# A change to a kernel

A Trainium2 kernel in Tile. Each change is traced through the code before it is run; then its result is given, and at the end why.

## The inputs

From the reference program:

~~~python
D_MODEL = 1024
BATCH = 1
SEQ = 128
DEPTH = 1
DEC_BATCH = 1
DEC_SEQ = 512
PAST_LEN = 128
GRID_W = 64
NA_HEADS = 8
HEAD_DIM = 64
NA_WIDTH = NA_HEADS * HEAD_DIM
WIN_R = 8
WIN_C = 16
ROPE_BASE = 10000.0
DN_HEADS = 8
DN_DK = 64
DN_DV = 64
DN_QK_WIDTH = DN_HEADS * DN_DK
DN_V_WIDTH = DN_HEADS * DN_DV
DN_CONV_CH = 2 * DN_QK_WIDTH + DN_V_WIDTH
CONV_W = 5
CHUNK = 64
D_FF = 4 * D_MODEL
N_MOD = 6
EPS = 1e-6
NEG_INF = -1e30
IN_SIZES = (NA_WIDTH, NA_WIDTH, NA_WIDTH, DN_CONV_CH, 2 * DN_HEADS, 2 * DN_HEADS, DN_V_WIDTH, D_MODEL, D_MODEL)
IN_COLS = 3 * NA_WIDTH + DN_CONV_CH + 4 * DN_HEADS + DN_V_WIDTH + 2 * D_MODEL
kernel_name = 'neighbourhood_deltanet_flow_step'
_drawn_inputs = setup_inputs
def setup_inputs(seed: int = 0) -> dict:
    key = jax.random.key(seed)
    ks = jax.random.split(key, 24)
    f32 = jnp.float32
    def nrm(k, shape, s):
        return jax.random.normal(k, shape, f32) * s
    dt = jnp.exp(jax.random.uniform(ks[16], (DEPTH, 2, DN_HEADS), f32, math.log(1e-3), math.log(1e-1)))
    return {
        'x_prompt': nrm(ks[0], (BATCH, SEQ, D_MODEL), 1.0),
        'x_sample': nrm(ks[1], (DEC_BATCH, DEC_SEQ, D_MODEL), 1.0),
        'c': nrm(ks[2], (DEC_BATCH, D_MODEL), 1.0),
        'cache_na_k': nrm(ks[3], (DEC_BATCH, DEPTH, NA_HEADS, PAST_LEN, HEAD_DIM), 1.0),
        'cache_na_v': nrm(ks[4], (DEC_BATCH, DEPTH, NA_HEADS, PAST_LEN, HEAD_DIM), 1.0),
        'state_delta': nrm(ks[5], (DEC_BATCH, DEPTH, 2, DN_HEADS, DN_DK, DN_DV), DN_DK ** -0.5),
        'c_ctx': nrm(ks[6], (D_MODEL,), 1.0),
        'w_ada': nrm(ks[7], (DEPTH, D_MODEL, N_MOD * D_MODEL), 0.5 * D_MODEL ** -0.5),
        'b_ada': nrm(ks[8], (DEPTH, N_MOD * D_MODEL), 0.02),
        'norm_pre1': 1.0 + nrm(ks[9], (DEPTH, D_MODEL), 0.05),
        'norm_post1': 1.0 + nrm(ks[10], (DEPTH, D_MODEL), 0.05),
        'norm_pre2': 1.0 + nrm(ks[11], (DEPTH, D_MODEL), 0.05),
        'norm_post2': 1.0 + nrm(ks[12], (DEPTH, D_MODEL), 0.05),
        'w_in': nrm(ks[13], (DEPTH, D_MODEL, IN_COLS), D_MODEL ** -0.5),
        'conv_w': nrm(ks[14], (DEPTH, CONV_W, DN_CONV_CH), CONV_W ** -0.5),
        'a_log': jnp.log(jax.random.uniform(ks[15], (DEPTH, 2, DN_HEADS), f32, 1.0, 16.0)),
        'dt_bias': dt + jnp.log(-jnp.expm1(-dt)),
        'dn_norm': 1.0 + nrm(ks[17], (DEPTH, DN_DV), 0.05),
        'na_rpb': nrm(ks[18], (DEPTH, NA_HEADS, 2 * WIN_R - 1, 2 * WIN_C - 1), 0.02),
        'w_ao': nrm(ks[19], (DEPTH, NA_WIDTH, D_MODEL), NA_WIDTH ** -0.5),
        'w_do': nrm(ks[20], (DEPTH, DN_V_WIDTH, D_MODEL), DN_V_WIDTH ** -0.5),
        'w_out': nrm(ks[21], (DEPTH, D_MODEL, D_MODEL), D_MODEL ** -0.5),
        'w_ff1': nrm(ks[22], (DEPTH, D_MODEL, D_FF), D_MODEL ** -0.5),
        'w_ff2': nrm(ks[23], (DEPTH, D_FF, D_MODEL), D_FF ** -0.5),
    }
def setup_inputs(seed=0):
    import zlib
    import numpy as np
    out = dict(_drawn_inputs(seed))
    spreads = {}
    factors = {'norm_post1': 3.523,
     'norm_pre2': 3.638,
     'norm_post2': 4.072,
     'dn_norm': 3.936,
     'na_rpb': 200.0,
     'cache_na_k': 2.699}
    for name, (base, spread) in spreads.items():
        noise = np.random.default_rng([zlib.crc32(name.encode()), seed]).standard_normal(out[name].shape)
        drawn = base * np.exp(spread * noise) if base else spread * noise
        out[name] = __import__('jax').numpy.asarray(drawn.astype(out[name].dtype))
    for name, factor in factors.items():
        out[name] = (out[name] * factor).astype(out[name].dtype)
    return out
~~~

## The kernel

This version passes the check below. Parts that the changes do not touch are left out, as marked.

~~~python
from contextlib import ExitStack
import numpy as np
import concourse.bass as bass
import concourse.tile as tile
from concourse import mybir
from concourse._compat import with_exitstack
F32 = mybir.dt.float32
F32R = mybir.dt.float32r
BF16 = mybir.dt.bfloat16
I32 = mybir.dt.int32
AF = mybir.ActivationFunctionType
ALU = mybir.AluOpType
AX = mybir.AxisListType
PSUM = bass.MemoryType.PSUM
P = 128
D = 1024
KT = 8
T = 640
HP = 4
EPS = 1e-6
NEG = -1e30
TILES = [(0, 128), (128, 128), (256, 128), (384, 128), (512, 128)]
HALVES = [(0, 320), (320, 320)]
FILL = ("qv", "vqmqmqmqmqmqmqmgmgagagagagagagaggagggggg")
PAIRS = [(0, 0), (1, 4), (2, 3), (3, 2), (4, 1)]
_CW = {}
# ... lines 27 to 29 left out
    same = (p[:, None] // 64) == (p[None, :] // 64)
# ... lines 31 to 65 left out
_CONST = _const_arrays()
def _rope_tables():
# ... lines 68 to 72 left out
    for half, pp in ((0, pos // 64), (1, pos % 64)):
# ... lines 74 to 79 left out
    return np.concatenate([np.tile(cos, (2, 1)), np.tile(sin, (2, 1))], 1).astype(np.float32)
@with_exitstack
def body(ctx: ExitStack, tc: tile.TileContext, I, O, dbg=None):
    nc = tc.nc
    dbg = dbg or {}
    V, S, G, PE = nc.vector, nc.scalar, nc.gpsimd, nc.tensor
    def dump(name, ap):
        if name in dbg:
            nc.sync.dma_start(dbg[name], ap)
    cpool = ctx.enter_context(tc.tile_pool(name="cpool", bufs=1))
    wpool = ctx.enter_context(tc.tile_pool(name="wpool", bufs=4))
    pp = ctx.enter_context(tc.tile_pool(name="pp", bufs=2, space=PSUM))
    def ps_mm():
        return pp.tile([P, 512], F32, tag="mm", name="ps_mm", bufs=2)
    def ps_tp():
        return pp.tile([P, 512], F32, tag="tp", name="ps_tp", bufs=2)
    def ps_tb():
        return pp.tile([P, 512], F32, tag="tb", name="ps_tb", bufs=1)
    tcnt = [0]
    def ps_t3():
        tcnt[0] += 1
        return ps_tp() if tcnt[0] % 3 else ps_tb()
    def ps_st(i):
        return pp.tile([P, 512], F32, tag=f"st{i}", name=f"ps_st{i}", bufs=1)
    cst = [cpool.tile([P, _CONST[0].shape[1]], F32, tag="cst", name="cst"), None]
    nc.scalar.dma_start(cst[0], I["consts0"])
    def C(n):
        i, o, w = _CW[n]
        return cst[i][:, o : o + w]
    ident = C("ident")
    idb = cpool.tile([P, 128], BF16, tag="idb", name="idb")
    V.tensor_copy(idb, ident)
    negb = cpool.tile([P, 3, 64], BF16, tag="negb", name="negb")
# ... lines 113 to 115 left out
    def newton_rsqrt(pool, x, n, tag, post=1.0):
        y = pool.tile([P, n], F32, tag=tag + "y", name=tag + "y")
        t = pool.tile([P, n], F32, tag=tag + "t", name=tag + "t")
        i = pool.tile([P, n], I32, tag=tag + "i", name=tag + "i")
        V.tensor_scalar(i, x.bitcast(I32), 1, None, op0=ALU.logical_shift_right)
        V.tensor_scalar(y.bitcast(I32), i, -1.0, float(0x5F3759DF), op0=ALU.mult, op1=ALU.add)
        for it in range(3):
            V.scalar_tensor_tensor(t, y, -0.5, y, op0=ALU.mult, op1=ALU.mult)
            V.tensor_tensor(t, t, x, op=ALU.mult)
            V.scalar_tensor_tensor(y, t, 1.5, y, op0=ALU.add, op1=ALU.mult)
        if post != 1.0:
            V.tensor_scalar(y, y, post, None, op0=ALU.mult)
        return y
# ... lines 129 to 132 left out
    def load_raw(src, pool=None, tag="raw"):
        if raw3[0] and tag == "raw":
            raw3[1] += 1
            if raw3[1] % 3 == 0:
                pool, tag = (raw3[0], 1), "raw3"
        pool = pool or (rawp if tag == "raw" else (wpool, 4))
        raw = pool[0].tile([P, 1024], F32, tag=tag, name="raw", bufs=pool[1])
        with tc.issue_after(behind[0]) if behind else ExitStack():
            lastd[0] = nc.sync.dma_start(raw, src).ins
        return raw
    def split(raw, kt, n, pool=None, eng=V):
        pool = pool or wpool
        hi = pool.tile([P, 1024], F32R, tag="whi", name="whi")
        lo = pool.tile([P, 1024], F32R, tag="wlo", name="wlo")
        S.copy(hi, raw)
        eng.tensor_tensor(lo, raw, hi.bitcast(F32), op=ALU.subtract)
        return [x.rearrange("p (k n) -> p k n", k=kt) for x in (hi, lo)]
    def load_w(src, kt, n, pool=None, eng=V):
        return split(load_raw(src), kt, n, pool, eng)
    def load_tok(src, n, pool=None):
        kt = 1024 // n
        res = []
        for i in range(src.shape[-1] // 1024):
            hi, lo = load_w(src[:, i * 1024 : i * 1024 + 1024], kt, n, pool)
            res += [(hi[:, j], lo[:, j]) for j in range(kt)]
        return res
    def mm3(out, pairs):
        n = len(pairs)
        for i, (ah, al, bh, bl) in enumerate(pairs):
            PE.matmul(out, ah, bh, start=(i == 0), stop=False)
            PE.matmul(out, ah, bl, start=False, stop=False)
            PE.matmul(out, al, bh, start=False, stop=(i == n - 1))
    csl = cpool.tile([P, KT, 32], F32, tag="csl", name="csl")
    b_ada = cpool.tile([P, 48], F32, tag="b_ada", name="b_ada")
    npre = cpool.tile([P, 16], F32, tag="npre", name="npre")
    mod1 = cpool.tile([P, 2, 8, 2], F32, tag="mod1", name="mod1")
    mod2 = cpool.tile([P, 2, 8, 2], F32, tag="mod2", name="mod2")
    g_d = tc.dram_tile([2, 2, D], F32, name="g_d")
    with tc.tile_pool(name="small0", bufs=1) as sp0:
        c2 = sp0.tile([P, 16], F32, tag="c2", name="c2")
# ... lines 173 to 175 left out
        th0 = sp0.tile([P, 16], F32, tag="th0", name="th0")
# ... lines 177 to 180 left out
    def ada_rows(c, pool):
        raws = [load_raw(I["w_ada"][c, :, i * 1024 : i * 1024 + 1024]).rearrange("p (k n) -> p k n", k=4) for i in range(2)]
        return ada_mul(raws, pool)
    def ada_mul(raws, pool):
        ps = ps_mm()
        for k in range(KT):
            g = k % 4
            PE.matmul(ps[32 * g : 32 * g + 32, :256], csl[:, k, :], raws[k // 4][:, g, :],
                      start=(k < 4), stop=(k >= 4), tile_position=(0, 32 * g))
        rows = pool.tile([P, 256], F32, tag="gth", name="adarow", bufs=3)
        S.copy(rows, ps[:, :256])
        return rows
    def ada_cols(rows, kk, dst, bcol, nsel, pool):
        pc = ps_mm()
        for i in range(2):
            PE.matmul(pc[:, 2 * i : 2 * i + 2], rows[:, i * 128 : i * 128 + 128], C("sel"), start=True, stop=True)
        V.tensor_scalar(dst[:, 0, kk], pc[:, 0:2], b_ada[:, bcol + kk : bcol + kk + 1], None, op0=ALU.add)
        t = pool.tile([P, 2], F32, tag="adat", name="adat", bufs=2)
        V.tensor_scalar(t, pc[:, 2:4], b_ada[:, bcol + 8 + kk : bcol + 9 + kk], 1.0, op0=ALU.add, op1=ALU.add)
        V.tensor_scalar(dst[:, 1, kk], t, npre[:, nsel * 8 + kk : nsel * 8 + kk + 1], None, op0=ALU.mult)
    def ada_gate(rows, which, j, pool, gb, gn):
        pc = ps_mm()
        PE.matmul(pc[:2, :256], C("sel"), rows, start=True, stop=True)
        V.tensor_tensor(gb, gb, pc[:2, :256], op=ALU.add)
        V.tensor_tensor(gb, gb, gn, op=ALU.mult)
        nc.sync.dma_start(g_d[which, :, j * 256 : j * 256 + 256], gb)
    def gate_bcast(which, pool):
        gB = pool.tile([P, 2, D], F32, tag="gB", name="gB", bufs=1)
        for r in range(2):
            nc.scalar.dma_start(gB[:, r], g_d[which, r : r + 1, :].to_broadcast([P, D]))
        return gB
    hctx = ExitStack()
    hpool = hctx.enter_context(tc.tile_pool(name="hpool", bufs=1))
    hhi = hpool.tile([P, KT, T], F32R, tag="hhi", name="hhi")
    hlo = hpool.tile([P, KT, T], F32R, tag="hlo", name="hlo")
    gctx = ExitStack()
    gp = gctx.enter_context(tc.tile_pool(name="gp", bufs=3, side="right", reuse_waits="tile"))
    rctx = ExitStack()
    tk = rctx.enter_context(tc.tile_pool(name="tk", bufs=1))
    ba = tk.tile([P, 5, 32], F32, tag="ba", name="ba")
    kqS = tk.tile([P, 2, HP, 644], F32, tag="kqS", name="kqS")
    kt = tk.tile([P, 5, 512], F32, tag="kt", name="kt")
    xa = [tk.tile([P, 2, 640], F32, tag=f"xa{i}", name=f"xa{i}") for i in range(2)]
    beta = tk.tile([P, 5, 16], F32, tag="beta", name="beta")
    E4 = tk.tile([P, 4, 5, 8], F32, tag="E4", name="E4")
    bp = tk.tile([P, 5, 16], F32, tag="bp", name="bp")
    EgS = tk.tile([P, 10, 2, 4], F32, tag="EgS", name="EgS")
    SX = tk.tile([P, 10, 5, 8], F32, tag="SX", name="SX")
    rq2 = tk.tile([P, 10, 8], F32, tag="rq2", name="rq2")
    z_d = tc.dram_tile([P, 5, 512], F32, name="z_d")
# ... lines 231 to 236 left out
    cv = cvx.enter_context(tc.tile_pool(name="cv", bufs=1, side="right", reuse_waits="tile"))
    rawp[:] = [cv, 4]
    n1 = _CW["rl"][1]
    cst[1] = cv.tile([P, n1], F32, tag="cst1", name="cst1")
    dnw = cv.tile([P, 512], F32, tag="dnw", name="dnw")
    ab = cv.tile([P, 64], F32, tag="ab", name="ab")
    cw = cv.tile([P, 60], F32, tag="cw", name="cw")
    with tc.tile_pool(name="xp", bufs=1, side="right") as xp:
# ... lines 245 to 249 left out
        with tc.manual_schedule(engines={mybir.EngineType.SP}):
# ... lines 251 to 253 left out
            ss = xp.tile([P, 5, 2], F32, tag="ss", name="ss")
            for a, b in ((0, 2), (2, 4), (4, 5)):
                for t in range(a, b):
                    for i in range(2):
                        sq = xp.tile([P, 512], F32, tag="xsq", name="xsq", bufs=2)
                        S.activation(sq, xh[i][:, t], AF.Square, accum_out=ss[:, t, i : i + 1])
                ms = xp.tile([P, 2], F32, tag="ms", name="ms", bufs=2)[:, : b - a]
# ... lines 261 to 277 left out
            AHEAD = 2
            for kk in range(KT + AHEAD):
# ... lines 280 to 289 left out
                hf = xp.tile([P, T], F32, tag="sq", name="hf", bufs=3)
                for r, sl in ((0, slice(0, 128)), (1, slice(128, 640))):
                    S.activation(hhi[:, k, sl], xT[k][:, sl], AF.Identity,
                                 scale=mod1[:, 1, k, r : r + 1], bias=mod1[:, 0, k, r : r + 1])
                    V.tensor_scalar(hf[:, sl], xT[k][:, sl], mod1[:, 1, k, r : r + 1], mod1[:, 0, k, r : r + 1],
                                    op0=ALU.mult, op1=ALU.add)
                V.tensor_tensor(hlo[:, k], hf, hhi[:, k].bitcast(F32), op=ALU.subtract)
                for t in range(5):
# ... lines 298 to 301 left out
                    PE.matmul(zps[t], al, bh, start=False, stop=(k == KT - 1))
            nc.sync.dma_start(cst[1], I["consts1"][:, :n1])
            nc.sync.dma_start(dnw, I["dn_norm_b"])
            nc.sync.dma_start(ab[:, 0:32], I["a_dt"])
            nc.sync.dma_start(cw, I["conv_c"])
    dump("hhi", hhi.bitcast(F32))
    dump("hlo", hlo.bitcast(F32))
    def tok_pairs(t, w):
        a, n = TILES[t]
        return [(hhi[:, k, a : a + n], hlo[:, k, a : a + n], *w[k]) for k in range(KT)]
    def feat_pairs(whi, wlo, half):
        a, w = HALVES[half]
        return [(whi[:, k], wlo[:, k], hhi[:, k, a : a + w], hlo[:, k, a : a + w]) for k in range(KT)]
    TS = [0] + [132 + 128 * t for t in range(4)]
    rawp[:] = [cv, 4]
    behind.append(lastd[0])
    for t in range(5):
        ps = zps[t]
        zz = cv.tile([P, 512], F32, tag="zz", name="zz", bufs=2)
        zt = cv.tile([P, 512], F32, tag="zt", name="zt", bufs=2)
        S.activation(zt, ps, AF.Tanh, scale=0.5)
        V.scalar_tensor_tensor(zz, zt, 1.0, ps, op0=ALU.add, op1=ALU.mult)
        G.tensor_tensor(zz, zz, dnw, op=ALU.mult)
        nc.scalar.dma_start(z_d[:, t], zz)
    wba = cv.tile([P, KT, 32], F32, tag="wba", name="wba")
    with tc.issue_after(lastd[0]):
        nc.sync.dma_start(wba, I["w_ba"])
    baT = cv.tile([P, T], F32, tag="baT", name="baT")
    for half in range(2):
# ... lines 331 to 345 left out
    t1 = cv.tile([P, 5, 16], F32, tag="t1", name="t1")
    t2 = cv.tile([P, 5, 16], F32, tag="t2", name="t2")
    t3 = cv.tile([P, 5, 16], F32, tag="t3", name="t3")
# ... lines 349 to 359 left out
    po = cv.tile([P, 5, 16], F32, tag="po", name="po")
# ... lines 361 to 366 left out
    gg = cv.tile([P, 5, 16], F32, tag="gg", name="gg")
# ... lines 368 to 387 left out
    for d, m in enumerate(("m_le", "m_ge")):
# ... lines 389 to 394 left out
        for i in range(3):
# ... lines 396 to 402 left out
            for par in range(2):
                nc.sync.dma_start(ai_d[5 * d : 5 * d + 5, i, par].rearrange("m h t -> h m t"), pos[:, :, 64 * par : 64 * par + 64])
            nc.sync.dma_start(aj_d[5 * d : 5 * d + 5, i].rearrange("m h t -> h m t"), neg)
    rls = tk.tile([P, 2, 640], F32R, tag="xa0", name="rls")
    rls = [rls[0:32, d] for d in range(2)]
# ... lines 408 to 410 left out
    cb = cbx.enter_context(tc.tile_pool(name="cb", bufs=1, side="right", reuse_waits="tile"))
    SF, SB = [cb.tile([P, 5, 5, 8], F32, tag=n, name=n) for n in ("SF", "SB")]
# ... lines 413 to 415 left out
    vsc = cb.tile([P, 2, 5, 8], F32, tag="vsc", name="vsc")
    cvb = [cb.tile([P, 648], F32, tag=f"cvb{i}", name=f"cvb{i}") for i in range(2)]
# ... lines 418 to 421 left out
    ss = cb.tile([P, 5, 8], F32, tag="ss", name="ss")
    vT = cb.tile([P, HP, 644], F32, tag="vT", name="vT")
    o, _ = _CW["h0"][1:]
    halves2 = cst[1][:, o + 127 : o + 129]
    for x in range(3):
        sT = (kqS[:, 1], kqS[:, 0], vT)[x]
        pss = ps_tb() if x == 0 else None
        for hp in range(HP):
# ... lines 430 to 438 left out
            y = cb.tile([P, 644], F32, tag="y", name="y", bufs=2)
# ... lines 440 to 443 left out
            ty = cb.tile([P, 644], F32, tag="ty", name="ty", bufs=1)
            S.activation(ty, y, AF.Tanh, scale=0.5)
            V.scalar_tensor_tensor(sT[:, hp], ty, 1.0, y, op0=ALU.add, op1=ALU.mult)
            if x == 0:
                s2 = cb.tile([P, 644], F32, tag="s2", name="s2", bufs=2)
# ... lines 449 to 451 left out
        for t in range(5) if x else ():
# ... lines 453 to 455 left out
            if x == 2:
                for d in range(2):
                    vs = cb.tile([P, 644], F32, tag=("s2", "y")[d], name="vs", bufs=2)[:, :512]
# ... lines 459 to 461 left out
            else:
                S.copy(kt[:, t], ps)
                s2 = cb.tile([P, 644], F32, tag="s2", name="s2", bufs=2)[:, :512]
                S.activation(s2, ps, AF.Square)
                V.tensor_reduce(ss[:, t], s2.rearrange("p (h d) -> p h d", h=8), axis=AX.X, op=ALU.add)
        if x < 2:
            s4 = cb.tile([P, 40], F32, tag="s4", name="s4")
            V.tensor_scalar(s4, ss.rearrange("p t h -> p (t h)") if x else pss[:, :40], 4 * EPS, None, op0=ALU.add)
            rs = newton_rsqrt(cb, s4, 40, "l2", post=(0.0625 if x == 0 else 1.0)).rearrange("p (t h) -> p t h", t=5)
            if x == 0:
                for y in (SF, SB):
                    G.tensor_copy(y[:, :, 4], rs)
                continue
            bb = bp.rearrange("p t (e h) -> p e t h", e=2)
            for d in range(2):
                G.tensor_tensor(bb[:, d], beta[:, :, 8 * d : 8 * d + 8], rs, op=ALU.mult)
            V.tensor_scalar(vsc[:, 1], bb[:, 1], 0.5, None, op0=ALU.mult)
            V.scalar_tensor_tensor(vsc[:, 0], s4.rearrange("p (t h) -> p t h", t=5), 0.5, rs, op0=ALU.mult, op1=ALU.mult)
            for d in range(2):
                G.tensor_tensor(bb[:, d], bb[:, d], rs, op=ALU.mult)
            G.tensor_copy(SF[:, :, 0], bb[:, 0])
            G.tensor_tensor(SF[:, :, 1], bb[:, 0], E4[:, 1], op=ALU.mult)
            G.tensor_tensor(SB[:, :, 2], bb[:, 1], E4[:, 2], op=ALU.mult)
            for par in range(2):
                sl = slice(64 * par, 64 * par + 64)
                G.tensor_copy(SX[sl, par : par + 9 : 2], SF[sl])
                G.tensor_copy(SX[sl, 1 - par], SB[sl, 0])
                G.tensor_copy(SX[sl, 3 - par : 10 - par : 2][:, ::-1], SB[sl, 1:5])
            V.scalar_tensor_tensor(rq2, SX[:, :, 4], 4.0 / 64, SX[:, :, 4], op0=ALU.mult, op1=ALU.mult)
    cbx.close()
# ... lines 492 to 497 left out
    dp = dpx.enter_context(tc.tile_pool(name="dp", bufs=1, side="right", reuse_waits="tile"))
    dn = dctx.enter_context(tc.tile_pool(name="dn", bufs=1, reuse_waits="tile"))
    rawp[:] = [gp, 2]
    kx = tk.tile([P, 2, 640], F32, tag="xa1", name="kx")
    KQb = [[dn.tile([P, 512], F32, tag=f"KQ{d}{i}", name=f"KQ{d}{i}") for d in range(2)] for i in range(2)]
    KQb.append([kx.rearrange("p a c -> p (a c)")[:, 512 * d : 512 * d + 512] for d in range(2)])
    YZb = [[dn.tile([P, 512], F32, tag=f"YZ{d}{i}", name=f"YZ{d}{i}") for i in range(2)] for d in range(2)]
# ... lines 505 to 507 left out
    def bch(ap):
        return ap.unsqueeze(2).to_broadcast([P, 8, 64])
    def h8(ap):
        return ap.rearrange("p (h d) -> p h d", h=8)
    def tmp(name):
        return dp.tile([P, 512], F32, tag="tmp", name=name, bufs=2)
    def transpose4(src, out, ps=None):
        ps = ps_tp() if ps is None else ps
        for hp in range(HP):
            PE.transpose(ps[:, hp * 128 : hp * 128 + 128], src[:, hp * 128 : hp * 128 + 128], ident)
        S.copy(out.rearrange("p a b -> p (a b)"), ps)
    def decay(rl, neg, ps, scale=1.0):
        PE.matmul(ps, rl[0:30, 0:128], rl[0:30, 128:640], start=True, stop=False)
        PE.matmul(h8(ps), idb, negb[:, neg].unsqueeze(1).to_broadcast([P, 8, 64]), start=False, stop=True)
        Dm = tmp("Dm")
        S.activation(Dm, ps, AF.Exp, scale=scale)
        return Dm
    def hq_view(ap):
        return ap.rearrange("p (a q d) -> p q a d", a=4, q=2)
    HS = [slice(0, 64), slice(64, 128)]
    def grams(m):
        res = [ps_tp().rearrange("p (i a d) -> p i a d", i=2, a=4) for hq in range(2)]
        for hp in range(HP):
            for par in range(2):
                a = TS[m] + 64 * par
                for hq, hs in enumerate(HS):
                    PE.matmul(res[hq][HS[par], :, hp], kqS[hs, 0, hp, a : a + 64], kqS[hs, :, hp, a : a + 64], start=True, stop=True)
        return res
    QD = [slice(32 * i, 32 * i + 32) for i in range(4)]
    seen = set()
    gr_d = tc.dram_tile([4, P, 1024], F32, name="gr_d")
    def prep(mf, mb, buf):
        U = dp.tile([P, 2, 512], F32, tag="U", name="U", bufs=2)
        KQD = [KQb[buf % 3][d] for d in range(2)]
# ... lines 542 to 547 left out
        gst = [dp.tile([P, 2, 2, 4, 64], F32, tag="gst", name="gst", bufs=2) for d in range(2)]
        for d, m in ((0, mf), (1, mb)):
            if m in seen:
                nc.sync.dma_start(gst[d].rearrange("p q i a d -> p (q i a d)"), gr_d[m - 1])
        yield
        def times(out, i, D, d):
            for hq in range(2):
                V.tensor_tensor(hq_view(out)[:, hq], gr[hq][:, i], hq_view(D)[:, hq], op=ALU.mult)
        for d, m in ((0, mf), (1, mb)):
# ... lines 557 to 559 left out
            DB = tmp("DB")
# ... lines 561 to 566 left out
            if gr is None or mf != mb:
                if known:
                    gr = [gst[d][:, hq] for hq in range(2)]
                else:
                    gr = grams(m)
                    if mf != mb:
                        for hq in range(2):
                            S.copy(gst[d][:, hq], gr[hq])
                        nc.sync.dma_start(gr_d[m - 1], gst[d].rearrange("p q i a d -> p (q i a d)"))
            def rest(d=d, Dm=Dm, DB=DB):
                times(U[:, d], 0, DB, d)
                times(KQD[d], 1, Dm, d)
                if d == 1:
                    elims.append(eliminate(U, pr))
            later(0, "post", rest)
            yield
        flat = lambda t: t.rearrange("p u c -> p (u c)")
        Yp, Zp = pr["Yp"], pr["Zp"]
        pg_ = ps_tb()
# ... lines 586 to 591 left out
        Gm = dp.tile([P, 16, 32], F32, tag="Gm", name="Gm")
# ... lines 593 to 600 left out
        Zp = dp.tile([P, 16, 32], F32, tag="Zq", name="Zq")
# ... lines 602 to 610 left out
        Gm = dp.tile([P, 16, 32], F32, tag="Gm", name="Gm")
# ... lines 612 to 632 left out
    def eliminate(U, pr):
        U5 = U.rearrange("p d (h b c) -> p b (d h) c", h=8, b=4)
        Ud = dp.tile([P, 16, 16], F32, tag="Ud", name="Ud")
# ... lines 636 to 639 left out
        Y = dp.tile([P, 16, 16], F32, tag="Yd", name="Yd")
        V.tensor_copy(Y, C("i16").unsqueeze(2).to_broadcast([P, 16, 16]))
        yield
        for q in range(15, 0, -1):
            w = 16 - q
            tq = dp.tile([P, 16, 16], F32, tag="tq", name="tq")
# ... lines 646 to 650 left out
        pr["Yp"] = Yp = dp.tile([P, 16, 32], F32, tag="Yp", name="Yp", bufs=2)
        pr["Zp"] = Zp = dp.tile([P, 16, 32], F32, tag="Zp", name="Zp")
# ... lines 653 to 656 left out
    def halves(si, m):
        a = si % 2
        return [(slice(64 * a, 64 * a + 64), m[0]), (slice(64 - 64 * a, 128 - 64 * a), m[1])]
    def rhs(si, m):
        r = dn.tile([P, 512], F32, tag="r", name="r", bufs=2)
        for d, (sl, mm) in enumerate(halves(si, m)):
            nc.sync.dma_start(r[sl], vs_d[d, mm, sl])
        return r
    def step(si, n, r, st, first, last=False):
        m = PAIRS[n]
        St = st[0]
        hv = halves(si, m)
        ts = [h[0] for h in hv]
        fx = [SX[:, si, i] for i in range(5)]
        def bhq(f, hq):
            return f[:, hq::2].unsqueeze(2).to_broadcast([P, 4, 64])
        if St is not None:
# ... lines 674 to 680 left out
            qS = dn.tile([P, 512], F32, tag="qS", name="qS", bufs=1)
            for h in range(8):
                hold[1] = S.activation(qS[:, 64 * h : 64 * h + 64], ps[h % 2][:, 1, h // 2], AF.Copy, scale=fx[3][:, h : h + 1]).ins
            kS = dn.tile([P, 512], F32, tag="kS", name="kS", bufs=1)
# ... lines 685 to 687 left out
        ot = dn.tile([P, 512], F32, tag="ot", name="ot", bufs=2)
        if not first:
            for sl, mm in hv:
                nc.sync.dma_start(ot[sl], o_d[mm, sl])
        if St is not None:
            yield
# ... lines 694 to 699 left out
        if not last:
            vd = dn.tile([P, 512], F32, tag="vd", name="vd", bufs=1)
            V.tensor_tensor(h8(vd), h8(pv), bch(fx[1]), op=ALU.mult)
        vn = dn.tile([P, 512], F32, tag="vn", name="vn", bufs=1)
        V.tensor_tensor(h8(vn), h8(pv), bch(fx[0]), op=ALU.mult)
        if not last:
            Sn = dn.tile([P, 2, HP, 64], F32, tag="S", name="S", bufs=2)
# ... lines 707 to 737 left out
        if first:
            for sl, mm in hv:
                later(0, "end", lambda mm=mm, sl=sl: nc.sync.dma_start(o_d[mm, sl], ot[sl]))
        else:
            finish_o(ot, hv, fx[4], rq2[:, si])
    def finish_o(ot, hv, rq, rq2):
        zt = dn.tile([P, 512], F32, tag="fzt", name="fzt")
        for sl, mm in hv:
            nc.sync.dma_start(zt[sl], z_d[sl, mm])
        def squares():
            fz = dn.tile([P, 512], F32, tag="kS", name="fz")
            S.activation(fz, ot, AF.Square)
            later(0, "end", lambda: norms(fz))
        def norms(fz):
            s8 = dn.tile([P, 8], F32, tag="fs8", name="fs8", bufs=2)
            V.tensor_reduce(s8, h8(fz), axis=AX.X, op=ALU.add)
            V.tensor_tensor(s8, s8, rq2, op=ALU.mult)
            V.tensor_scalar(s8, s8, EPS, None, op0=ALU.add)
            rs = newton_rsqrt(dn, s8, 8, "fo")
            V.tensor_tensor(rs, rs, rq, op=ALU.mult)
            later(1, "end", lambda: product(rs))
        def product(rs):
            V.tensor_tensor(h8(zt), h8(zt), bch(rs), op=ALU.mult)
            V.tensor_tensor(ot, ot, zt, op=ALU.mult)
            later(1, "mid", turned)
        def turned():
            oT = dn.tile([P, HP, 128], F32, tag="fzt", name="oT")
            transpose4(ot, oT, ps_tb())
            later(0, "end", lambda: store(oT))
        def store(oT):
            for sl, mm in hv:
                a = TILES[mm][0]
                nc.sync.dma_start(od_d[:, :, a + sl.start : a + sl.stop].rearrange("a p t -> p a t"), oT[:, :, sl])
        later(1, "mid", squares)
    class Unit:
        def __init__(self, ch, i):
            self.ch, self.i, self.extra = ch, i, []
            self.src = I[dict(v="w_v", q="w_qk", g="w_gate")[ch]][i]
        def load(self):
            self.raw = [load_raw(self.src[:, b * 1024 : b * 1024 + 1024]) for b in range(self.src.shape[-1] // 1024)]
        def cast(self):
            self.w = [[wpool.tile([P, 1024], F32R, tag=t, name=t) for t in ("whi", "wlo")] for _ in self.raw]
            for raw, (hi, lo) in zip(self.raw, self.w):
                S.copy(hi, raw)
        def sub(self):
            for raw, (hi, lo) in zip(self.raw, self.w):
                V.tensor_tensor(lo, raw, hi.bitcast(F32), op=ALU.subtract)
            kt = 4 if self.ch == "v" else 8
            self.w = [[x.rearrange("p (k n) -> p k n", k=kt) for x in w] for w in self.w]
        def group(self, g):
            if self.ch == "v":
                return tok_pairs(g, [(w[0][:, j], w[1][:, j]) for w in self.w for j in range(4)]), 256
            return feat_pairs(*self.w[0], g), 320
        def out(self, g, ps, n):
            ch, i = self.ch, self.i
            y = gp.tile([P, 320], F32, tag="gth", name="gth")[:, :n]
# ... lines 794 to 807 left out
            for t, w in to:
                later(0, "end", lambda t=t, w=w: nc.sync.dma_start(t, y[:, :w]))
        def run(self):
            for g in range(5 if self.ch == "v" else 2):
                pairs, n = self.group(g)
                ps = ps_mm()[:, :n]
                for k, (ah, al, bh, bl) in enumerate(pairs):
                    PE.matmul(ps, ah, bh, start=(k == 0), stop=False)
                    PE.matmul(ps, ah, bl, start=False, stop=False)
                    PE.matmul(ps, al, bh, start=False, stop=(k == KT - 1))
                    if k == KT - 1:
                        self.out(g, ps, n)
                    yield 3 * n / 2400
        def load_extra(self):
            self.raws = [[load_raw(I["w_ada"][c, :, b * 1024 : b * 1024 + 1024], tag=t).rearrange("p (k n) -> p k n", k=4)
                          for b, t in enumerate(("whi", "wlo"))] for _, _, c in self.extra]
        def run_extra(self):
            for (ch, i, c), raws in zip(self.extra, self.raws):
                rows = ada_mul(raws, gp)
                if ch == "m":
                    later(1, "mid", lambda: ada_cols(rows, i, mod2, 24, 1, gp))
                else:
                    gn = gp.tile([2, 256], F32, tag="gth", name="gbn", bufs=3)
                    gb = dn.tile([2, 256], F32, tag="gb", name="gb")
                    for j, x in enumerate((gb, gn)):
                        nc.sync.dma_start(x, I["gate_c"][i // 4, i % 4, j])
                    later(1, "mid", lambda: ada_gate(rows, i // 4, i % 4, gp, gb, gn))
                yield 0.9
    def units(kinds):
        res = []
        for ch in kinds:
            i = cnts[ch]
            cnts[ch] += 1
            if ch in "ma":
                res[-1].extra.append((ch, i, (8 if ch == "m" else 16) + i))
            else:
                res.append(Unit(ch, i))
        return res
# ... lines 846 to 848 left out
    now = [0]
    def later(slots, phase, f):
        plan.setdefault((now[0] + slots, phase), []).append(f)
    def do(phase):
        for f in plan.pop((now[0], phase), ()):
            f()
    for u in units(FILL[0]):
# ... lines 856 to 858 left out
        for _ in u.run():
            do("end")
    raw3[0] = dn
    us = units(FILL[1])
    us[0].load()
# ... lines 864 to 868 left out
    def dense():
        for j, u in enumerate(us):
            if j + 1 < len(us):
                us[j + 1].load_extra()
            if j + 3 < len(us):
                us[j + 3].load()
            if j + 1 < len(us):
                us[j + 1].cast()
                later(0, "post", us[j + 1].sub)
            yield from u.run()
            yield from u.run_extra()
    E_ = mybir.EngineType
    with tc.manual_schedule(engines={E_.PE, E_.DVE, E_.Activation, E_.SP}):
        stream = dense()
        def slot(*parts, elim=0, us=2.8):
            for g in parts:
                next(g, None)
            do("mid")
            t = 0
            while t < us:
                c = next(stream, None)
                if c is None:
                    break
                t += c
            do("end")
            for e in range(elim):
                if e == 2:
                    do("post")
                while elims and next(elims[0], 0) == 0:
                    elims.pop(0)
            do("post")
            now[0] += 1
            return t > 0
# ... lines 902 to 904 left out
        for _ in range(3):
            slot(preps[0], us=3.2)
        next(preps[1])
        for _ in range(3):
            slot(preps[1], elim=5, us=3.2)
        slot(elim=4, us=3.2)
        for _ in range(3):
            slot(preps[0], elim=3)
        st = [None]
        r = rhs(0, PAIRS[0])
        for n in range(5):
            P0, P1, P2 = [preps[i] if i < 5 else none for i in (n, n + 1, n + 2)]
            s_ = step(2 * n, n, r, st, n <= 2)
            if n == 0:
                slot(P0, elim=3)
            else:
                slot(s_, P0, elim=1)
            next(P2, None)
            slot(P2, elim=2)
            r = rhs(2 * n + 1, PAIRS[n])
            slot(s_, elim=1)
            slot(P2, elim=2)
            slot(s_, P2)
            s_ = step(2 * n + 1, n, r, st, 0 < n <= 2, n == 4)
            slot(s_, elim=2)
            slot(P1, elim=3)
            if n < 4:
                r = rhs(2 * n + 2, PAIRS[n + 1])
            slot(s_, elim=2)
            if n == 0:
                so, si_ = [x.rearrange("(e k) (a q v) -> q k e a v", e=2, q=2, v=64) for x in (O["st"], I["state"])]
                S0 = dn.tile([P, 2, HP, 64], F32, tag="S", name="S0", bufs=2)
                for d in range(2):
                    for hq, hs in enumerate(HS):
                        nc.sync.dma_start(S0[hs, d], si_[hq, :, d])
            slot(P1, elim=2)
            slot(s_, elim=1)
            if n == 0:
                for d in range(2):
                    for hq, hs in enumerate(HS):
                        nc.sync.dma_start(so[hq, :, d], st[0][hs, d])
                st[0] = S0
            slot(P1, elim=3)
            if n == 3:
                dpx.close()
        raw3[0] = None
        while slot() or plan:
            pass
    dump("od", od_d)
# ... lines 954 to 958 left out
    mb = mctx.enter_context(tc.tile_pool(name="mb", bufs=1, reuse_waits="tile"))
    brh = [None, mb.tile([P, HP, T], F32R, tag="aoh", name="aoh")][::-1]
    brl = [None, mb.tile([P, HP, T], F32R, tag="aol", name="aol")][::-1]
    dop = mb.tile([P, KT, T], F32, tag="dop", name="dop")
    mg = mctx.enter_context(tc.tile_pool(name="mg", bufs=1, reuse_waits="tile"))
    mcx = ExitStack()
    mc = mcx.enter_context(tc.tile_pool(name="mc", bufs=1, reuse_waits="tile"))
    with (
        tc.tile_pool(name="at0", bufs=2, side="right", reuse_waits="tile") as at0,
        tc.tile_pool(name="at", bufs=2, side="right", reuse_waits="tile") as at,
    ):
        def load_vw(hp):
            vw = at.tile([P, 4, 2, 256], F32, tag="vw", name="vw", bufs=1)
            for b in range(4):
                for kt in range(2):
                    nc.scalar.dma_start(vw[:, b, kt], v_rc[4 * kt : 4 * kt + 4, W0[b] : W0[b] + 32, hp * 128 : hp * 128 + 256])
            return vw
# ... lines 976 to 978 left out
        rope = at0.tile([P, 1024], F32, tag="rope", name="rope", bufs=1)
        nc.scalar.dma_start(rope, I["rope"])
        ckT = at0.tile([P, HP, 128], F32, tag="ckT", name="ckT", bufs=1)
        nc.scalar.dma_start(ckT, I["ckT"])
        cvt = at0.tile([P, 512], F32, tag="cvt", name="cvt", bufs=1)
        nc.scalar.dma_start(cvt, I["cv"])
        vctx = at0.tile([P, 512], F32, tag="vctx", name="vctx", bufs=1)
        nc.scalar.dma_start(vctx, v_d[0])
        bias = [at0.tile([P, 384], F32, tag=f"bias{i}", name=f"bias{i}", bufs=1) for i in range(4)]
# ... lines 988 to 991 left out
        for hp in range(HP):
# ... lines 993 to 999 left out
            for mi in range(2):
                x = at0.tile([P, T], F32, tag=f"qk{mi}", name=f"qk{mi}", bufs=(1, 2)[mi])
                nc.scalar.dma_start(x, qk_d[hp, mi])
                xs = at0.tile([P, 512], F32, tag="xs", name="xs", bufs=1)
                V.stream_shuffle(xs, x[:, 128:640], swap)
                V.tensor_tensor(xs, xs, rope[:, 512:1024], op=ALU.mult)
                if mi == 0:
                    qb = at0.tile([P, T], F32, tag="qb", name="qb")
# ... lines 1008 to 1018 left out
            for b in range(5):
# ... lines 1020 to 1034 left out
                for hq, ps in enumerate(sps):
                    h = 2 * hp + hq
                    st = at.tile([P, 8], F32, tag="st", name="st", bufs=4)
                    pr = at.tile([P, 384], F32, tag="pr", name="pr", bufs=3)
                    if b < 4:
# ... lines 1040 to 1045 left out
                        s = at.tile([P, 384], F32, tag="s", name="s")
# ... lines 1047 to 1056 left out
                    pT = at.tile([P, 384], F32, tag="pT", name="pT", bufs=3)
# ... lines 1058 to 1076 left out
    TG = [(0, 3), (3, 5)]
    def by_tile(ap):
        return ap.rearrange("p (t c) -> p t c", c=128)
    octx = ExitStack()
    wo = []
    def load_wo(n, pool):
        for _ in range(n):
            i = len(wo) // 4
            hi, lo = load_w(I["w_out"][i // 2, :, i % 2 * 1024 : i % 2 * 1024 + 1024], 4, 256, pool)
            wo.extend((hi[:, j], lo[:, j]) for j in range(4))
    if True:
        brh[1] = mc.tile([P, HP, T], F32R, tag="doh", name="doh")
        brl[1] = mc.tile([P, HP, T], F32R, tag="dol", name="dol")
        for hp in range(HP):
            raw = mg.tile([P, T], F32, tag="gl", name="oraw", bufs=2)
# ... lines 1092 to 1094 left out
        for i in (1, 0):
            if i == 0:
                mcx.close()
                gctx.close()
                fr = lctx.enter_context(tc.tile_pool(name="fr", bufs=5, side="right", reuse_waits="tile"))
                rawp[:] = [fr, 5]
                mp = lctx.enter_context(tc.tile_pool(name="mp", bufs=1, side="right", reuse_waits="tile"))
                mhi = mp.tile([P, 5, KT, 128], F32R, tag="mhi", name="mhi")
                mlo = mp.tile([P, 5, KT, 128], F32R, tag="mlo", name="mlo")
                woA = octx.enter_context(tc.tile_pool(name="woA", bufs=3, side="right", reuse_waits="tile"))
            for c in range(4):
# ... lines 1106 to 1108 left out
                for mi in range(2):
                    j = 2 * c + mi
                    g = mg.tile([P, T], F32, tag="gl", name="gl", bufs=2)
                    nc.scalar.dma_start(g, gt_d[2 * j + i])
                    for t0, t1 in TG:
                        sl = slice(t0 * 128, t1 * 128)
                        w = (t1 - t0) * 128
                        ps = ps_mm()
                        mm3(ps[:, :w], [(whi[:, k, mi * 128 : mi * 128 + 128], wlo[:, k, mi * 128 : mi * 128 + 128],
                                         brh[i][:, k, sl], brl[i][:, k, sl]) for k in range(HP)])
                        ga, da = g[:, sl], dop[:, j, sl]
                        V.scalar_tensor_tensor(da if i else ga, ga, 1.0, ps[:, :w], op0=ALU.add, op1=ALU.mult)
                        if i == 0:
# ... lines 1122 to 1128 left out
    h2p = lctx.enter_context(tc.tile_pool(name="h2p", bufs=1, reuse_waits="tile"))
    h2f = h2p.tile([P, 5, KT, 128], F32, tag="h2f", name="h2f")
    with (
        octx,
        tc.tile_pool(name="woB", bufs=5, side="right", reuse_waits="tile") as woB,
        tc.tile_pool(name="my", bufs=2, reuse_waits="tile") as my,
    ):
        gB1 = gate_bcast(0, my)
        load_wo(5, woB)
        for t in range(5):
            r = 0 if t == 0 else 1
            x1 = my.tile([P, D], F32, tag="x1", name="x1")
# ... lines 1141 to 1145 left out
            sy = my.tile([P, 8], F32, tag="sy", name="sy")
            xn = my.tile([P, D], F32, tag="xn", name="xn", bufs=2)
# ... lines 1148 to 1153 left out
            xn = my.tile([P, D], F32, tag="xn", name="xn", bufs=2)
            for i in range(2):
                sl = slice(i * 512, i * 512 + 512)
                V.scalar_tensor_tensor(xn[:, sl], py[i], sy[:, 4:5], gB1[:, r, sl], op0=ALU.mult, op1=ALU.mult)
                V.tensor_tensor(x1[:, sl], x1[:, sl], xn[:, sl], op=ALU.add)
            nc.sync.dma_start(x1_d[t], x1)
            s1 = my.tile([P, 8], F32, tag="s1", name="s1")
            xn = my.tile([P, D], F32, tag="xn", name="xn", bufs=2)
# ... lines 1162 to 1177 left out
    fa = lctx.enter_context(tc.tile_pool(name="ffa", bufs=1, reuse_waits="tile"))
    QN = {(0, 0): "c11", (0, 1): "c12", (1, 0): "c21", (1, 1): "c22"}
    def quad(x, kh, th):
        return x[:, :, 4 * kh : 4 * kh + 4, 64 * th : 64 * th + 64]
    def f_tiles():
        return {q: fa.tile([P, 2, 320], F32, tag=n, name=n) for q, n in QN.items()}
    def sm(name, a=None, b=None):
        x = fa.tile([P, 1024], F32, tag="sm", name=name, bufs=4)
        if a is not None:
            G.tensor_tensor(x, a, b, op=ALU.add)
        return x
    def sm_dram(name, a, b):
        x = sm(name)
        nc.sync.dma_start(x, a)
        nc.gpsimd.dma_start(x, b, accum_op=ALU.add)
        return x
    def ps_ff(i):
        return ps_mm() if i < 2 else ps_st(i - 2)
# ... lines 1196 to 1219 left out
        def prod(raw, B, ps, first=True):
            hi, lo = split(raw, 4, 256)
            for s in range(2):
                fs = slice(s * 128, s * 128 + 128)
                for k in range(4):
                    bh, bl = [t[:, k] if len(t.shape) == 3 else t[:, :, k] for t in B]
                    o = ps[s] if len(bh.shape) == 2 else ps[s].rearrange("p (t c) -> p t c", c=64)
                    PE.matmul(o, hi[:, k, fs], bh, start=(first and k == 0), stop=False, skip_group_check=not first)
                    PE.matmul(o, hi[:, k, fs], bl, start=False, stop=False, skip_group_check=not first)
                    PE.matmul(o, lo[:, k, fs], bh, start=False, stop=(k == 3), skip_group_check=not first)
        def so_far(out, ps):
            for s in range(2):
                S.copy(out[:, s], ps[s])
        def add(out, a, ps):
            for s in range(2):
                V.tensor_tensor(out[:, s], a[:, s], ps[s], op=ALU.add)
        def done(out, op=ALU.min):
            V.scalar_tensor_tensor(out, out, 0.0, out, op0=op, op1=ALU.mult)
# ... lines 1238 to 1262 left out
    def fsplit(hi, lo, x, eng=V, neg=False):
        if neg:
            S.mul(hi, x, -1.0)
            V.scalar_tensor_tensor(lo, x, -1.0, hi.bitcast(F32), op0=ALU.mult, op1=ALU.subtract)
        else:
            S.copy(hi, x)
            eng.tensor_tensor(lo, x, hi.bitcast(F32), op=ALU.subtract)
    def fprompt(c, tl):
        for (fh, th), x in c.items():
            fsplit(*[y[:, 2 * fh : 2 * fh + 2, 64 * th : 64 * th + 64] for y in tl], x[:, :, 0:64])
        return tl
    def fops(c, eng=G):
        res = {"pr": fprompt(c, [fa.tile([P, 4, 128], F32R, tag="pr" + n, name="pr" + n, bufs=2) for n in "hl"])}
        def op(name, x, neg=False):
            tl = [fa.tile([P, 2, 256], F32R, tag=name + n, name=name + n) for n in "hl"]
            fsplit(*tl, x, neg=neg)
            res[name] = tl
# ... lines 1280 to 1292 left out
    def w2(g, kh, nh):
        return I["w_ff2"][2 * g + nh, :, kh * 1024 : kh * 1024 + 1024]
    def w2_raw(g, kh, nh):
        return load_raw(w2(g, kh, nh))
    def collect(dst, ps, first):
        if first:
            S.copy(dst, ps)
        else:
            V.tensor_tensor(dst, dst, ps, op=ALU.add)
# ... lines 1302 to 1307 left out
        def banks():
            return [ps_tb(), ps_st(2)]
        def prod(name, w, ps, dst, first=True, new=False):
            for pair in range(2):
                for k in range(2):
                    ah, al = [t[:, k, pair * 128 : pair * 128 + 128] for t in f[name]]
                    PE.matmul(ps[pair], ah, w[0][:, k], start=(first and k == 0), stop=False, skip_group_check=not first)
                    PE.matmul(ps[pair], ah, w[1][:, k], start=False, stop=False, skip_group_check=not first)
                    PE.matmul(ps[pair], al, w[0][:, k], start=False, stop=(k == 1), skip_group_check=not first)
                collect(R[dst][:, pair], ps[pair], new and g == 0)
        def prompt(n, w0, w1):
            ps = ps_tb()
            mm3(ps, [(f["pr"][0][:, 2 * i + k], f["pr"][1][:, 2 * i + k], w[0][:, k], w[1][:, k])
                     for i, w in enumerate((w0, w1)) for k in range(2)])
            collect(R[4][:, n], ps, g == 0)
# ... lines 1323 to 1340 left out
    tpl = tctx.enter_context(tc.tile_pool(name="tpl", bufs=1, side="right", reuse_waits="tile"))
    q11, q12, q21, q22 = [quad(h2f, *q) for q in ((0, 0), (0, 1), (1, 0), (1, 1))]
    TT = []
    for i, (o, a, b) in enumerate(((q11, q12, q11), (q12, q22, q12), (q22, q22, q11), (q21, q22, q21))):
        if i < 3:
            th = [tpl.tile([P, 4, 320], F32R, tag=f"T{i}{n}", name=f"T{i}{n}") for n in "hl"]
# ... lines 1347 to 1353 left out
    TT = [TT[0], TT[2], TT[1]]
    for g in range(1, 8):
        c = ff1(g)
        if g == 1:
            R = h2p.tile([P, 5, 2, 512], F32, tag="h2f", name="R")
            R = [R[:, i] for i in range(5)]
        if g == 7:
            fl = [x.rearrange("p t k c -> p (t k c)") for x in
                  (mp.tile([P, 5, KT, 128], F32R, tag=n, name="f7") for n in ("mhi", "mlo"))]
# ... lines 1363 to 1371 left out
    with tc.tile_pool(name="fin", bufs=2, side="right", reuse_waits="tile") as fin_:
        gB2 = gate_bcast(1, fin_)
        w = {(kh, nh): split(w2_raw(7, kh, nh), 2, 512) for nh in range(2) for kh in range(2)}
        for blk in (None, (0, 0), (1, 0), (0, 1), (1, 1)):
# ... lines 1376 to 1385 left out
            x1 = fin_.tile([P, D], F32, tag="x1", name="x1")
# ... lines 1387 to 1395 left out
            sq = fin_.tile([P, D], F32, tag="xn", name="fsq2")
            s1 = fin_.tile([P, 8], F32, tag="fs1", name="fs1")
# ... lines 1398 to 1410 left out
_OUT = {"y": (5, P, D), "kc": (HP, P, 128), "vc": (P, 512), "st": (P, 512)}
def _layout(i):
# ... lines 1413 to 1420 left out
    def tiles(w, kt, n):
        N = w.shape[1]
        return w.reshape(kt, P, N // n, n).transpose(2, 1, 0, 3).reshape(N // n, P, kt * n)
# ... lines 1424 to 1445 left out
    a["dn_norm_b"] = np.broadcast_to(np.tile(i["dn_norm"][0], 8), (P, 512))
# ... lines 1447 to 1469 left out
def kernel(**inputs):
# ... lines 1471 to 1474 left out
    arrays, I, O = {}, {}, {}
    for n, v in a.items():
        arrays[f"in_{n}_dram"] = v
        I[n] = nc.dram_tensor(f"in_{n}_dram", v.shape, mybir.dt.from_np(v.dtype), kind="ExternalInput").ap()
    for n, s in _OUT.items():
        O[n] = nc.dram_tensor(f"out_{n}_dram", s, F32, kind="ExternalOutput").ap()
# ... lines 1481 to 1495 left out
~~~

## The check

Each version is built for the chip and then run in the instruction-level simulator with its race detector on. The run must end, and the outputs must be finite and agree with the reference within bounds. A version can fail by a data race, a semaphore race, a deadlock, NaN or inf, wrong values, a read of memory that it has not written, or a refusal by the build. The simulator fills memory that was never written with NaN and refuses most reads of bytes that still belong to an earlier tile. Tile gives a tile its slot at its first write; tiles of one tag take their slots in the order in which the code first writes them, while other ready work may be reordered; a deadlock over slots is found when the kernel is built.

## Change 1, to the kernel above

~~~diff
--- before.py
+++ after.py
@@ -920,15 +920,17 @@
             else:
                 slot(s_, P0, elim=1)
             next(P2, None)
-            slot(P2, elim=2)
+            if n < 3:
+                slot(P2, elim=2)
             r = rhs(2 * n + 1, PAIRS[n])
             slot(s_, elim=1)
-            slot(P2, elim=2)
+            if n < 3:
+                slot(P2, elim=2)
             slot(s_, P2)
             s_ = step(2 * n + 1, n, r, st, 0 < n <= 2, n == 4)
             slot(s_, elim=2)
-            slot(P1, elim=3)
             if n < 4:
+                slot(P1, elim=3)
                 r = rhs(2 * n + 2, PAIRS[n + 1])
             slot(s_, elim=2)
             if n == 0:
@@ -937,14 +939,16 @@
                 for d in range(2):
                     for hq, hs in enumerate(HS):
                         nc.sync.dma_start(S0[hs, d], si_[hq, :, d])
-            slot(P1, elim=2)
+            if n < 4:
+                slot(P1, elim=2)
             slot(s_, elim=1)
             if n == 0:
                 for d in range(2):
                     for hq, hs in enumerate(HS):
                         nc.sync.dma_start(so[hq, :, d], st[0][hs, d])
                 st[0] = S0
-            slot(P1, elim=3)
+            if n < 4:
+                slot(P1, elim=3)
             if n == 3:
                 dpx.close()
         raw3[0] = None
~~~

### Trace

1. The diff, hunk by hunk.
 - Two `slot(P2, elim=2)` calls now run only for n < 3. At n = 3 and n = 4, P2 is `none`, so each call would give no prep work, but would give one slot: "mid", dense stream, "end", two elimination steps, "post", `now[0] += 1`.
 - `slot(P1, elim=3)` moves under `if n < 4`, before the `rhs` call.
 - `slot(P1, elim=2)` and the last `slot(P1, elim=3)` run only for n < 4.
 - No tile, tag, shape or index is edited. What moves is the placement of `later` work against `step`, for tags `fzt`, `kS`, `ot`, `raw`, `raw3`, `Yp`, `Zp`.

2. Slots per trip. An old trip has 11. New trips: n = 0, 1, 2 keep 11; n = 3 has 9; n = 4 has 6: `slot(s_, P0)`, `slot(s_)`, `slot(s_, P2)`, then three `slot(s_, ...)` for the second step. Can a planned entry be skipped? `later` files under `now[0] + slots`, and `now[0]` still rises by one per slot, so every key is met. After the loop `while slot() or plan` drains the rest. Nothing is lost.

3. The dense stream. Do raw loads now fall after `raw3[0] = None`, leaving only the two `raw` slots? A `q` or `g` unit costs 2·8·0.4 = 6.4, the `v` unit 5·8·0.32 = 12.8, an extra 0.9. `FILL[1]` gives roughly 175 in all. Ten prologue slots take about 32 and the 48 loop slots about 134, together about 166, where the old 55 gave about 186. So the tail now holds some dense work. The last load is issued by `us[j + 3].load()` four units before the end, near 149, still inside the loop. The load placement is unaffected.

4. Eliminations. Does prep 4 read `pr["Yp"]` before `eliminate` sets it? The printed parts place the append of its `eliminate` around `slot(s_, P2)` of n = 2. Steps from there: 2+3+2+2+1+3 = 13 in n = 2. In n = 3 there were 1+2+1+2+0+2 = 8 before `slot(P1, elim=3)`; now there are 1+1+0+2 = 4. So 21 becomes 17. The printed part of `eliminate` has one yield, then a loop over q = 15..1, then `pr["Yp"]`. With one yield per q the seventeenth step sets it. The yields in the loop and the lines after `Zp` are left out, as are parts of `prep`, so this margin stays unresolved and carries no verdict.

5. `dpx.close()` at the end of n = 3. Prep 4 still has its part in n = 4 through `slot(s_, P0)`, as before, and its three P1 slots precede the close as before. The calls to the prep generator keep their number and order. Nothing new is exposed.

6. The deferred output chain. `finish_o` is called while `step` runs as a part of some slot F. It creates `zt` with tag `fzt` and writes it at once with `nc.sync.dma_start(zt[sl], z_d[sl, mm])`. The chain follows:
 - `later(1, "mid", squares)`: F+1 mid.
 - `later(0, "end", ...norms)`: F+1 end.
 - `later(1, "end", ...product)`: F+2 end, the last read of `zt`.
 - `later(1, "mid", turned)`: F+3 mid; `oT` takes tag `fzt`, first written by `S.copy` in `transpose4`.
 - `store`: F+3 end.
 
 `dn` has `bufs=1` and neither tile overrides it, so `zt` and `oT` share one slot. The order of first writes must be zt1, oT1, zt2, oT2. In `slot`, the parts run by `next(g, None)` before `do("mid")`. Hence the next `finish_o` must lie at F+4 or later.

7. Which steps call it? `step(2 * n, n, r, st, n <= 2)` is not `first` for n = 3 and 4; `step(2 * n + 1, ..., 0 < n <= 2, n == 4)` is not `first` for n = 0, 3, 4. Each of these steps gets three `next` calls, and `finish_o` is reached at the end of it.
 - n = 0, second step, to n = 3, first step: far apart.
 - n = 3, first to second: slots after A are s_, P1, s_, P1, s_, so the gap is 5. The guard `n < 4` keeps both P1 slots. Good.
 - n = 3 second (B) to n = 4 first: P1 at B+1, then `slot(s_, P0)` B+2, `slot(s_)` B+3, `slot(s_, P2)` B+4. The gap went from 6 to 4. oT1 is written at B+3 mid, before zt2 at B+4. This one holds.
 - n = 4 first (F) to second: old s_, P1, s_, P1, s_, gap 5. Now s_ F+1, s_ F+2, s_ F+3: gap 3.
 
 If the generator finished at its second `next` instead, both ends would move alike and the gap would remain 3.

8. What happens at F+3 in n = 4? The part runs `finish_o` of the last step: zt2's DMA enters SP. Then `do("mid")` runs `turned` of the preceding step: oT1's `S.copy` enters ACT. zt2 is first-written ahead of oT1, so zt2 takes the slot once zt1 is released by product at F+2. oT1 then needs zt2 released. zt2's last reader is product2, `V.tensor_tensor(ot, ot, zt, ...)`, at F+5. Product2 needs `rs`, from `norms(fz)`, which needs squares2, `S.activation(fz, ot, AF.Square)`, filed at F+4 mid on ACT.

9. Can ACT run squares2 before the copy of oT1? `tc.manual_schedule(engines={E_.PE, E_.DVE, E_.Activation, E_.SP})` holds ACT to the code's order, and the Trainium skill's PSUM page says the ScalarE queue is strict FIFO. So: copy of oT1 waits for release of zt2; that waits for product2; product2 for norms2; norms2 for squares2; squares2 stands behind the copy of oT1 on ACT. The cycle closes with no timing in it.

10. Other tags of the chain. `kS` carries both `kS` and `fz`: fz1 is written at F+1 mid. The second step's `kS` is written in one of its parts at F+1 to F+3, in the left-out part of `step` around it; exact placement is not settled here. `ot` has two buffers: ot1 is read by the transposes at F+3, ot2 belongs to the second step, and no third follows. This adds nothing.

11. Weighing. The elimination margin in step 4 is possible but rests on unseen yields. The inverted order of `zt` and `oT` on the single `fzt` slot in n = 4 is certain from printed lines. The forecast is a deadlock over slots, found when the kernel is built.

Verdict before the run: it deadlocks (chance of passing: 6 in 100).

### Result

The version deadlocked.

~~~text
DeadlockException: Deadlock detected!
Tile qk1_7677 (needed by I-7678, InstDMACopy from kernel.py::1006) is waiting for a slot of tag 'qk1' (without tag= or offset=, a tile's tag is its name) of pool 'at0' (bufs=2); all of that tag's slots are held by qk1_7226, qk1_7447.
Tile ps_tp_7278 (needed by I-7280, InstMatmult from kernel.py::1032) is waiting for a slot of tag 'tp' of pool 'pp' (bufs=2); all of that tag's slots are held by ps_tp_7233, ps_tp_7234.
Tile qk0_7889 (needed by I-7890, InstDMACopy from kernel.py::1006) is waiting for a slot of tag 'qk0' (without tag= or offset=, a tile's tag is its name) of pool 'at0' (bufs=1); all of that tag's slots are held by qk0_7668.
Tile oT_7078 (needed by I-7084, InstTensorCopy from kernel.py::518) is waiting for a slot of tag 'fzt' of pool 'dn' (bufs=1); all of that tag's slots are held by fzt_7075.
Tile qb_7673 (needed by I-7674, InstTensorCopy from kernel.py::1012) is waiting for a slot of tag 'qb' (without tag= or offset=, a tile's tag is its name) of pool 'at0' (bufs=2); all of that tag's slots are held by qb_7222, qb_7443.
If the tiles on a line above must be live at the same time, raise bufs= for their tag or give some of them another tag.
  line 1485, in kernel: with tile.TileContext(nc, schedule_with_timeline_sim=True) as tc:
~~~

## Trying a fix

Steps 6 to 9 already found it. oT_7078, the output of the InstTensorCopy I-7084 in transpose4, waits for the one fzt slot of pool dn, held by fzt_7075, the later zt. The qk, qb and ps_tp tiles belong to code after the loop.

~~~diff
--- before.py
+++ after.py
@@ -742,7 +742,4 @@
             finish_o(ot, hv, fx[4], rq2[:, si])
     def finish_o(ot, hv, rq, rq2):
-        zt = dn.tile([P, 512], F32, tag="fzt", name="fzt")
-        for sl, mm in hv:
-            nc.sync.dma_start(zt[sl], z_d[sl, mm])
         def squares():
             fz = dn.tile([P, 512], F32, tag="kS", name="fz")
@@ -750,4 +747,7 @@
             later(0, "end", lambda: norms(fz))
         def norms(fz):
+            zt = dn.tile([P, 512], F32, tag="fzt", name="fzt")
+            for sl, mm in hv:
+                nc.sync.dma_start(zt[sl], z_d[sl, mm])
             s8 = dn.tile([P, 8], F32, tag="fs8", name="fs8", bufs=2)
             V.tensor_reduce(s8, h8(fz), axis=AX.X, op=ALU.add)
@@ -756,6 +756,6 @@
             rs = newton_rsqrt(dn, s8, 8, "fo")
             V.tensor_tensor(rs, rs, rq, op=ALU.mult)
-            later(1, "end", lambda: product(rs))
-        def product(rs):
+            later(1, "end", lambda: product(rs, zt))
+        def product(rs, zt):
             V.tensor_tensor(h8(zt), h8(zt), bch(rs), op=ALU.mult)
             V.tensor_tensor(ot, ot, zt, op=ALU.mult)
~~~

The load of zt moves to the end of F+1, still one slot before product. With the gap of 3, zt2 is first written at the end of F+4, after oT1 at F+3 mid and its store at F+3 end, and all removed slots stay removed. The risk is the elimination count of 17: the build got past the lookup of pr["Yp"], but writes after a left-out yield could still come too late. A longer wait on SP looks harmless. Chance of passing: 77 in 100.

The patched version passed the check.

The run confirms that the new order builds and gives right values in the simulator; the patched version was not run on a chip. It cures the fault, since `zt` now takes its slot after the earlier `oT` even at a gap of 3, and every slot stays removed. It gives up lead time: the load is issued one slot before `product`, not two. The elimination count of 17 passed with it.

## Why change 1 failed

Tiles of one tag are first written in the order in which the code writes them, by the check's description, and `manual_schedule` keeps `Activation` in code order. In n = 4 the later `zt` was first written before the earlier `oT` on the single `fzt` slot. The copy into `oT` then waited for that `zt` to be released, and its release needed `squares` of the last step, which stood behind the copy on `Activation`. Before the change, a gap of 5 slots in n = 4 kept `turned`, three slots after `finish_o`, ahead of the next `zt`.

On a chip. The build stops while the instructions are being ordered, so no program exists and nothing reaches a chip.

The trace in hindsight. Step 8 decided it, on step 7's gap of 3, and step 9 closed the cycle. Recounted: trips of 11, 9 and 6 slots; gaps of 5, 4 and 3; elimination steps 21 before, 17 after. Step 7 took the third `next` as the end of `step`, whose lines are partly left out; its check of the second `next` also gives 3.

Step 4 rested on unseen yields, and step 10 left the place of `kS` open. Tracing went on to the `at0` tiles, so no missing `pr["Yp"]` stopped it. The patched version keeps the same slots and elimination steps and passes, so neither doubt was a fault there.

To carry over. When slots are removed from a hand-ordered schedule with work deferred by slot count, recount for each tag whose slots the next unit can fill whether that unit's first write still comes after the previous unit's deferred write under that tag. Where it does not, the build deadlocks if the release of the next unit's tile needs work that stands behind the deferred write on an engine held to code order. Check the shortest remaining gap, here the last trip.
